# A change to a kernel

A Trainium2 kernel in Tile. Each change is traced through the code before it is run; then its result is given, and at the end why.

## The reference

~~~python
import jax, jax.numpy as jnp
from jax import lax
import numpy as np
D_MODEL = 1024
BATCH = 1
SEQ = 1024
DEPTH = 1
CHUNK = 64
MIX_WIDTH = D_MODEL
POOL_WIDTH = MIX_WIDTH // 2
POOL_WINDOWS = (2, 4, 8, 16)
POOL_GROUPS = len(POOL_WINDOWS)
POOL_GROUP_DIM = POOL_WIDTH // POOL_GROUPS
HGRN_WIDTH = MIX_WIDTH - POOL_WIDTH
HGRN_EXPAND = 128
HGRN_HEADS = HGRN_WIDTH // HGRN_EXPAND
HGRN_DK = HGRN_EXPAND
HGRN_DV = HGRN_WIDTH // HGRN_HEADS
IN_COLS = POOL_WIDTH + 4 * HGRN_WIDTH
D_FF = 2816
CONV_WIDTH = 3
LN_EPS = 1e-5
RMS_EPS = 1e-6
ALPHA = (2.0 * DEPTH) ** 0.25
BETA = (8.0 * DEPTH) ** -0.25
kernel_name = "hymba_pool_hgrn2_deepnorm_block"
def layer_norm(x, g, b):
    xf = x.astype(jnp.float32)
    mu = jnp.mean(xf, axis=-1, keepdims=True)
    var = jnp.mean(jnp.square(xf - mu), axis=-1, keepdims=True)
    y = (xf - mu) * lax.rsqrt(var + LN_EPS)
    return (y * g + b).astype(x.dtype)
def pool_mixer(xp, pool_w, pool_scale):
    B, T, _ = xp.shape
    xf = xp.astype(jnp.float32)
    cs0 = jnp.pad(jnp.cumsum(xf, axis=1), ((0, 0), (1, 0), (0, 0)))
    pos = jnp.arange(1, T + 1, dtype=jnp.float32)
    outs = []
    for gi, w in enumerate(POOL_WINDOWS):
        sl = slice(gi * POOL_GROUP_DIM, (gi + 1) * POOL_GROUP_DIM)
        c = cs0[..., sl]
        lagged = jnp.pad(c, ((0, 0), (w - 1, 0), (0, 0)))[:, :T]
        mean = (c[:, 1:] - lagged) / jnp.minimum(pos, float(w))[None, :, None]
        d = (mean - xf[..., sl]).astype(xp.dtype)
        outs.append(jnp.einsum('btc,cd->btd', d, pool_w[gi]))
    return jnp.concatenate(outs, axis=-1) * pool_scale
def hgrn2_mixer(q, f_pre, i, g, lb, gnorm_w):
    B, T, _ = q.shape
    nC = T // CHUNK
    H = HGRN_HEADS
    lbf = lb.astype(jnp.float32)
    forget = lbf + (1.0 - lbf) * jax.nn.sigmoid(f_pre.astype(jnp.float32))
    log_f = jnp.log(forget)
    k = 1.0 - forget
    qf = jax.nn.silu(q.astype(jnp.float32))
    def to_chunks(t, d):
        return t.astype(jnp.float32).reshape(B, nC, CHUNK, H, d).transpose(1, 0, 3, 2, 4)
    qh, lfh, kh = to_chunks(qf, HGRN_DK), to_chunks(log_f, HGRN_DK), to_chunks(k, HGRN_DK)
    vh = to_chunks(i, HGRN_DV)
    causal = jnp.tril(jnp.ones((CHUNK, CHUNK), dtype=bool))
    def step(S, inp):
        qc, lfc, kc, vc = inp
        b = jnp.cumsum(lfc, axis=2)
        diff = b[:, :, :, None, :] - b[:, :, None, :, :]
        decay = jnp.exp(jnp.where(causal[:, :, None], diff, -jnp.inf))
        scores = jnp.einsum('bhtd,bhsd,bhtsd->bhts', qc, kc, decay)
        o = jnp.einsum('bhts,bhse->bhte', scores, vc) \
            + jnp.einsum('bhtd,bhde->bhte', qc * jnp.exp(b), S)
        b_last = b[:, :, -1:, :]
        S = jnp.exp(b_last)[:, :, 0, :, None] * S \
            + jnp.einsum('bhsd,bhse->bhde', kc * jnp.exp(b_last - b), vc)
        return S, o
    S0 = jnp.zeros((B, H, HGRN_DK, HGRN_DV), jnp.float32)
    _, o = lax.scan(step, S0, (qh, lfh, kh, vh))
    o = o.transpose(1, 0, 3, 2, 4).reshape(B, T, H, HGRN_DV)
    o = o * lax.rsqrt(jnp.mean(jnp.square(o), axis=-1, keepdims=True) + RMS_EPS) * gnorm_w
    o = o * jax.nn.silu(g.astype(jnp.float32).reshape(B, T, H, HGRN_DV))
    return o.reshape(B, T, HGRN_WIDTH).astype(q.dtype)
def conv_gated_mlp(h, w_up, conv_w, conv_b, w_down):
    u = jnp.einsum('btd,df->btf', h, w_up)
    T = u.shape[1]
    up = jnp.pad(u, ((0, 0), (CONV_WIDTH - 1, 0), (0, 0)))
    uc = conv_b + sum(conv_w[j] * up[:, j:j + T] for j in range(CONV_WIDTH))
    a, v = jnp.split(uc, 2, axis=-1)
    return jnp.einsum('btf,fd->btd', jax.nn.gelu(a) * v, w_down)
def setup_inputs(seed: int = 0) -> dict:
    key = jax.random.key(seed)
    ks = jax.random.split(key, 16)
    n = jax.random.normal
    f32 = jnp.float32
    return {
        "x": n(ks[0], (BATCH, SEQ, D_MODEL), f32),
        "w_in": n(ks[1], (DEPTH, D_MODEL, IN_COLS), f32) * D_MODEL ** -0.5,
        "pool_w": n(ks[2], (DEPTH, POOL_GROUPS, POOL_GROUP_DIM, POOL_GROUP_DIM), f32) * POOL_GROUP_DIM ** -0.5,
        "pool_scale": 1.0 + 0.02 * n(ks[3], (DEPTH, POOL_WIDTH), f32),
        "hgrn_lb": n(ks[4], (DEPTH + 1, HGRN_WIDTH), f32),
        "hgrn_gnorm": 1.0 + 0.02 * n(ks[5], (DEPTH, HGRN_DV), f32),
        "w_out": n(ks[6], (DEPTH, MIX_WIDTH, D_MODEL), f32) * (MIX_WIDTH ** -0.5 * BETA),
        "ln1_g": 1.0 + 0.02 * n(ks[7], (DEPTH, D_MODEL), f32),
        "ln1_b": 0.02 * n(ks[8], (DEPTH, D_MODEL), f32),
        "w_up": n(ks[9], (DEPTH, D_MODEL, 2 * D_FF), f32) * D_MODEL ** -0.5,
        "conv_w": n(ks[10], (DEPTH, CONV_WIDTH, 2 * D_FF), f32) * CONV_WIDTH ** -0.5,
        "conv_b": 0.02 * n(ks[11], (DEPTH, 2 * D_FF), f32),
        "w_down": n(ks[12], (DEPTH, D_FF, D_MODEL), f32) * (D_FF ** -0.5 * BETA),
        "ln2_g": 1.0 + 0.02 * n(ks[13], (DEPTH, D_MODEL), f32),
        "ln2_b": 0.02 * n(ks[14], (DEPTH, D_MODEL), f32),
    }
def reference(x, w_in, pool_w, pool_scale, hgrn_lb, hgrn_gnorm, w_out, ln1_g, ln1_b,
              w_up, conv_w, conv_b, w_down, ln2_g, ln2_b):
    lb_all = jnp.cumsum(jax.nn.softmax(hgrn_lb.astype(jnp.float32), axis=0), axis=0)
    splits = [POOL_WIDTH, POOL_WIDTH + HGRN_WIDTH, POOL_WIDTH + 2 * HGRN_WIDTH,
              POOL_WIDTH + 3 * HGRN_WIDTH]
    h = x
    for l in range(DEPTH):
        proj = jnp.einsum('btd,dc->btc', h, w_in[l])
        xp, q, f_pre, i, g = jnp.split(proj, splits, axis=-1)
        y_a = pool_mixer(xp, pool_w[l], pool_scale[l])
        y_b = hgrn2_mixer(q, f_pre, i, g, lb_all[l], hgrn_gnorm[l])
        mix = jnp.einsum('btc,cd->btd', jnp.concatenate([y_a, y_b], axis=-1), w_out[l])
        h = layer_norm(ALPHA * h + mix, ln1_g[l], ln1_b[l])
        ffn = conv_gated_mlp(h, w_up[l], conv_w[l], conv_b[l], w_down[l])
        h = layer_norm(ALPHA * h + ffn, ln2_g[l], ln2_b[l])
    return h
_first_inputs = setup_inputs
def setup_inputs(seed=0):
    import zlib
    import numpy as np
    out = dict(_first_inputs(seed))
    spreads = {}
    factors = {'pool_scale': 8.0,
     'hgrn_lb': 2.865,
     'hgrn_gnorm': 8.0,
     'ln1_g': 2.728,
     'ln1_b': 2.846,
     'conv_b': 6.511,
     'ln2_g': 2.739,
     'ln2_b': 2.874}
    for name, (base, spread) in spreads.items():
        noise = np.random.default_rng([zlib.crc32(name.encode()), seed]).standard_normal(out[name].shape)
        drawn = base * np.exp(spread * noise) if base else spread * noise
        out[name] = __import__('jax').numpy.asarray(drawn.astype(out[name].dtype))
    for name, factor in factors.items():
        out[name] = (out[name] * factor).astype(out[name].dtype)
    return out
_narrow_inputs = setup_inputs
def setup_inputs(seed=0):
    out = dict(_narrow_inputs(seed))
    wider = {'pool_scale': 3.52, 'hgrn_gnorm': 4.19, 'ln2_g': 3.08, 'ln2_b': 3.08}
    for name, times in wider.items():
        mean = out[name].mean()
        out[name] = (mean + times * (out[name] - mean)).astype(out[name].dtype)
    return out
_drawn_inputs = setup_inputs
def setup_inputs(seed=0):
    import zlib
    import numpy as np
    out = dict(_drawn_inputs(seed))
    spreads = {}
    factors = {}
    for name, (base, spread) in spreads.items():
        noise = np.random.default_rng([zlib.crc32(name.encode()), seed]).standard_normal(out[name].shape)
        drawn = base * np.exp(spread * noise) if base else spread * noise
        out[name] = __import__('jax').numpy.asarray(drawn.astype(out[name].dtype))
    for name, factor in factors.items():
        out[name] = (out[name] * factor).astype(out[name].dtype)
    return out
~~~

## The kernel

This version passes the check below.

~~~python
from contextlib import ExitStack
import numpy as np
import concourse.bass as bass
import concourse.tile as tile
from concourse import mybir
from concourse._compat import with_exitstack
F32 = mybir.dt.float32
F32R = mybir.dt.float32r
U8 = mybir.dt.uint8
AF = mybir.ActivationFunctionType
ALU = mybir.AluOpType
AX = mybir.AxisListType
P = 128
T = 1024
D = 1024
KT = D // P
NH = 4
CW = 512
NC = T // P
NL = 7
DFF = 2816
NF = DFF // P
GRP = (2,) * 9 + (4,)
ALPHA = 2.0 ** 0.25
LN_EPS = 1e-5
RMS_EPS = 1e-6
PK_LB, PK_PS, PK_CW, PK_CB, PK_IC = 0, 8, 12, 12 + 6 * NF, 12 + 8 * NF
PK_GN = PK_IC + 64
PK_N = PK_GN + 1
SCRATCH = 1024
LEVEL_GAP = 4.0
@with_exitstack
def block_kernel(ctx: ExitStack, tc: tile.TileContext, x, xT, w_ct, w_i, pool_w, w_out, w_up, w_down, pk, rows, masks, ident, out):
    nc = tc.nc
    V, A, G, PE = nc.vector, nc.scalar, nc.gpsimd, nc.tensor
    const = ctx.enter_context(tc.tile_pool(name="const", bufs=1))
    lnp = ctx.enter_context(tc.tile_pool(name="lnp", bufs=1))
    small = ctx.enter_context(tc.tile_pool(name="small", bufs=4))
    rawp = ctx.enter_context(tc.tile_pool(name="rawp", bufs=3))
    big = ctx.enter_context(tc.tile_pool(name="big", bufs=1))
    wp = ctx.enter_context(tc.tile_pool(name="wp", bufs=5))
    ps = ctx.enter_context(tc.tile_pool(name="ps", bufs=4, space=bass.MemoryType.PSUM))
    def unit():
        return ps.tile([P, 1024], F32, tag="u", name="u")
    def raw(src, pieces=1):
        r = rawp.tile([P, 1024], F32, tag="raw", name="raw")
        c = 1024 // pieces
        for i in range(pieces):
            nc.sync.dma_start(out=r[:, i * c:(i + 1) * c], in_=src[:, i * c:(i + 1) * c])
        return r
    def split(r, h, l):
        A.activation(out=h, in_=r, func=AF.Copy)
        V.tensor_tensor(out=l, in0=r, in1=h.bitcast(F32), op=ALU.subtract)
    def wpair():
        return wp.tile([P, 1024], F32R, tag="wh", name="wh"), wp.tile([P, 1024], F32R, tag="wl", name="wl")
    def weight(src, pieces=1):
        r = raw(src, pieces)
        h, l = wpair()
        c = 1024 // pieces
        for i in range(pieces):
            s = slice(i * c, (i + 1) * c)
            split(r[:, s], h[:, s], l[:, s])
        return h, l
    halves = [slice(0, 512), slice(512, 1024)]
    def mm3(o, ah, al, bh, bl, start, stop):
        PE.matmul(o, lhsT=ah, rhs=bh, start=start, stop=False)
        PE.matmul(o, lhsT=ah, rhs=bl, start=False, stop=False)
        PE.matmul(o, lhsT=al, rhs=bh, start=False, stop=stop)
    clock = [0.0]
    sides = []
    def tick(us):
        clock[0] += us
    def side(gen):
        sides.append([clock[0], gen])
    def pump(drain=False):
        while True:
            due = [s for s in sides if drain or s[0] <= clock[0]]
            if not due:
                return
            s = min(due, key=lambda e: e[0])
            try:
                s[0] = max(s[0], clock[0]) + next(s[1])
            except StopIteration:
                sides.remove(s)
    pkt = const.tile([P, PK_N], F32, name="pkt")
    identt = const.tile([P, P], F32, name="identt")
    onest = const.tile([P, P], F32R, name="onest")
    maskt = const.tile([P, NL, 512], U8, name="maskt")
    lbt = const.tile([P, 2, NH], F32, name="lbt")
    epst = const.tile([P, 2], F32, name="epst")
    bh = big.tile([P, KT, T], F32R, name="bh")
    bl = big.tile([P, KT, T], F32R, name="bl")
    def load_x(k, pieces):
        r = rawp.tile([P, 1024], F32, tag="raw", name="rawx")
        c = 1024 // pieces
        for i in range(pieces):
            s = slice(i * c, (i + 1) * c)
            nc.sync.dma_start(out=r[:, s], in_=xT[k, :, s])
            split(r[:, s], bh[:, k, s], bl[:, k, s])
    hgp = tc.tile_pool(name="hgp", bufs=1)
    hg = hgp.__enter__()
    sets = [[hg.tile([P, 1024], F32, name=f"hg{i}_{j}") for j in range(5)] for i in range(2)]
    yo = [hg.tile([P, 1024], F32, name=f"yo{j}") for j in range(NH)]
    vt = [hg.tile([P, 2, CW], F32, name=f"vt{j}") for j in range(4)]
    def proj_c(u, w, k, n):
        ns = slice(n * 512, (n + 1) * 512)
        ks = slice(k * P, (k + 1) * P)
        mm3(u[:, ns], w[0][:, ks], w[1][:, ks], bh[:, k, ns], bl[:, k, ns], k == 0, k == KT - 1)
    def proj_tile(w, k_outer=False):
        u = unit()
        kn = [(k, n) for k in range(KT) for n in range(2)] if k_outer else [(k, n) for n in range(2) for k in range(KT)]
        for k, n in kn:
            proj_c(u, w, k, n)
            tick(0.65)
            pump()
        return u
    def proj_i(ws):
        for tp in range(4):
            u = unit()
            for hf in range(2):
                ts = slice((2 * tp + hf) * P, (2 * tp + hf + 1) * P)
                o = u[:, hf * 512:(hf + 1) * 512]
                for k in range(KT):
                    ks = slice((k % 2) * 512, (k % 2 + 1) * 512)
                    wh, wl = ws[k // 2]
                    mm3(o, bh[:, k, ts], bl[:, k, ts], wh[:, ks], wl[:, ks], k == 0, k == KT - 1)
                    tick(0.65)
                    pump()
            A.activation(out=vt[tp], in_=u.rearrange("p (a b) -> p a b", a=2), func=AF.Copy)
            done.add(("v", tp))
    done = set()
    def col(c):
        return c // 2 * P + c % 2 * 512
    def vchunk(c, hs):
        j = c // 2 + c % 2 * 4
        return vt[j // 2][:, j % 2, hs]
    def view(t, off, *dims):
        return bass.AP(tensor=t.tensor, offset=off, ap=[[1024, P], *dims])
    def natural(ap, e):
        v = ap.rearrange("p (q e t) -> p q e t", e=2, t=P)[:, :, e, :]
        return v[:, :, ::-1] if e else v
    def stored(ap, e):
        return ap[:, e * 512:(e + 1) * 512].rearrange("p (q t) -> p q t", t=P)
    def column_sums(v):
        h, l = wpair()
        split(v, h, l)
        yield 2.5
        u = unit()
        for n in range(2):
            PE.matmul(u[:, halves[n]], lhsT=onest, rhs=h[:, halves[n]], start=True, stop=False)
            PE.matmul(u[:, halves[n]], lhsT=onest, rhs=l[:, halves[n]], start=False, stop=True)
        tick(0.9)
        return u
    def hgrn_head(h, uf, uq):
        F, K, Q, QF, sc = sets[h % 2]
        A.activation(out=F, in_=uf, func=AF.Sigmoid)
        V.tensor_scalar(out=F, in0=F, scalar1=lbt[:, 1, h:h + 1], scalar2=lbt[:, 0, h:h + 1], op0=ALU.mult, op1=ALU.add)
        V.tensor_scalar(out=K, in0=F, scalar1=-1.0, scalar2=1.0, op0=ALU.mult, op1=ALU.add)
        A.activation(out=Q, in_=uq, func=AF.Sigmoid)
        V.tensor_tensor(out=Q, in0=uq, in1=Q, op=ALU.mult)
        V.tensor_tensor(out=QF, in0=Q, in1=F, op=ALU.mult)
        V.tensor_tensor(out=Q, in0=Q, in1=K, op=ALU.mult)
        G.memset(sc, 0.0)
        yield 5.0
        ud = yield from column_sums(Q)
        V.copy_predicated(out=sc.rearrange("p (o c) -> p o c", o=2),
                          mask=maskt[:, 0:1, :].broadcast_to([P, 2, 512]),
                          data=ud.rearrange("p (o c) -> p o c", o=2))
        for lv in range(NL):
            hh = 1 << lv
            nb = 256 // hh
            def first(t, run=1, n=None):
                return view(t, 0, [512 + hh, 2], [2 * hh, nb], [run, n or hh])
            def second(t, run=1, n=None):
                return view(t, hh, [512 - hh, 2], [2 * hh, nb], [run, n or hh])
            km = Q[:, halves[lv % 2]]
            A.activation(out=km.rearrange("p (b o t) -> p o b t", o=2, t=hh), in_=first(K), func=AF.Copy)
            yield 0.8
            ul = unit()
            for p in range(4):
                PE.matmul(ul[:, p * P:(p + 1) * P], lhsT=km[:, p * P:(p + 1) * P],
                          rhs=view(QF, p * P + hh, [2 * hh, 64 // hh], [512 - hh, 2], [1, hh]), start=True, stop=True)
            tick(0.9)
            V.tensor_tensor(out=first(K), in0=first(K), in1=second(F, 0), op=ALU.mult)
            V.tensor_tensor(out=second(QF), in0=second(QF), in1=first(F, 0), op=ALU.mult)
            o_t = "p (b o t) -> p o b t"
            V.copy_predicated(out=second(sc), mask=maskt[:, lv, :].rearrange(o_t, o=2, t=hh), data=ul[:, :512].rearrange(o_t, o=2, t=hh))
            V.tensor_tensor(out=view(F, 0, [512, 2], [2 * hh, nb]), in0=first(F, 1, 1).squeeze(3), in1=second(F, 1, 1).squeeze(3), op=ALU.mult)
            yield LEVEL_GAP
        while ("v", 3) not in done:
            yield 1.0
        hs = slice(h * P, (h + 1) * P)
        ut = unit()
        for c in range(NC - 1):
            PE.transpose(out=ut[:, c * P:(c + 1) * P], in_=K[:, col(c):col(c) + P], identity=identt)
        tick(1.0)
        KTr = Q
        A.activation(out=KTr[:, :7 * P], in_=ut[:, :7 * P], func=AF.Copy)
        yield 2.5
        up = unit()
        for c in range(NC - 1):
            PE.matmul(up[:, c * P:(c + 1) * P], lhsT=KTr[:, c * P:(c + 1) * P], rhs=vchunk(c, hs), start=True, stop=True)
        tick(1.5)
        S = K
        V.tensor_copy(out=S[:, 0:P], in_=up[:, 0:P])
        for c in range(1, NC - 1):
            cs = slice(c * P, (c + 1) * P)
            V.scalar_tensor_tensor(out=S[:, cs], in0=S[:, (c - 1) * P:c * P], scalar=F[:, col(c):col(c) + 1], in1=up[:, cs], op0=ALU.mult, op1=ALU.add)
        yield 4.0
        uo = unit()
        for c in range(NC):
            cs = slice(col(c), col(c) + P)
            PE.matmul(uo[:, cs], lhsT=vchunk(c, hs), rhs=sc[:, cs], start=True, stop=c == 0)
            if c:
                PE.matmul(uo[:, cs], lhsT=S[:, (c - 1) * P:c * P], rhs=QF[:, cs], start=False, stop=True)
        tick(3.3)
        sq = F
        A.activation(out=sq, in_=uo, func=AF.Square)
        us = yield from column_sums(sq)
        rs = Q
        A.activation(out=rs, in_=us, func=AF.Sqrt, scale=1.0 / P, bias=epst[:, 1:2])
        V.reciprocal(out=rs, in_=rs)
        V.scalar_tensor_tensor(out=yo[h], in0=uo, scalar=pkt[:, PK_GN:PK_GN + 1], in1=rs, op0=ALU.mult, op1=ALU.mult)
    def pool_group(g, u, bufs, y):
        b0, b1, b2 = bufs
        for e in range(2):
            A.activation(out=natural(b0, e), in_=stored(u, e), func=AF.Copy)
        cur = b0
        yield 1.0
        for i in range(g + 1):
            w = 1 << i
            nxt = b1 if i % 2 == 0 else b2
            V.tensor_tensor(out=nxt[:, w:], in0=cur[:, w:], in1=cur[:, :T - w], op=ALU.add)
            G.tensor_copy(out=nxt[:, :w], in_=cur[:, :w])
            cur = nxt
            yield 1.3
        w = 2 << g
        G.tensor_tensor(out=cur[:, :16], in0=cur[:, :16], in1=pkt[:, PK_IC + 16 * g:PK_IC + 16 * (g + 1)], op=ALU.mult)
        G.tensor_tensor(out=cur[:, :16], in0=cur[:, :16], in1=b0[:, :16], op=ALU.subtract)
        V.scalar_tensor_tensor(out=cur[:, 16:], in0=cur[:, 16:], scalar=1.0 / w, in1=b0[:, 16:], op0=ALU.mult, op1=ALU.subtract)
        yield 1.3
        dh, dl = wpair()
        split(cur, dh, dl)
        yield 3.0
        gs = slice(g * P, (g + 1) * P)
        u2 = unit()
        for n in range(2):
            ns = slice(n * 512, (n + 1) * 512)
            mm3(u2[:, ns], pwh[:, gs], pwl[:, gs], dh[:, ns], dl[:, ns], True, True)
        tick(1.3)
        A.activation(out=y, in_=u2, func=AF.Identity, scale=pkt[:, PK_PS + g:PK_PS + g + 1])
    w0 = weight(w_ct[0], 2)
    load_x(0, 2)
    w1 = weight(w_ct[1])
    load_x(1, 1)
    w2 = weight(w_ct[2])
    nc.sync.dma_start(out=pkt, in_=pk)
    u0, u1, u2 = unit(), unit(), unit()
    for k in range(KT):
        if k >= 2:
            load_x(k, 1)
        if k == KT - 1:
            wq1 = weight(w_ct[3])
        for u, w in ((u0, w0), (u1, w1), (u2, w2)):
            for n in range(2):
                proj_c(u, w, k, n)
    mraw = sets[1][0][:, :NL * P]
    nc.sync.dma_start(out=mraw, in_=masks)
    nc.sync.dma_start(out=identt, in_=ident)
    for lv in range(NL):
        G.tensor_copy(out=maskt[:, lv, :].rearrange("p (c t) -> p c t", t=P),
                      in_=mraw[:, lv * P:(lv + 1) * P].rearrange("p (o t) -> p o t", o=1).broadcast_to([P, 4, P]))
    ones = sets[1][1][:, :P]
    G.memset(ones, 1.0)
    A.activation(out=onest, in_=ones, func=AF.Copy)
    V.memset(epst[:, 0:1], -0.5)
    V.memset(epst[:, 1:2], RMS_EPS)
    l3 = pkt[:, PK_LB:PK_LB + 8].rearrange("p (r h) -> p r h", r=2)
    mx = small.tile([P, NH], F32, tag="mx", name="mx")
    ex = small.tile([P, 2, NH], F32, tag="ex", name="ex")
    V.tensor_tensor(out=mx, in0=l3[:, 0, :], in1=l3[:, 1, :], op=ALU.max)
    for r in range(2):
        V.tensor_tensor(out=ex[:, r, :], in0=l3[:, r, :], in1=mx, op=ALU.subtract)
    A.activation(out=ex, in_=ex, func=AF.Exp)
    V.tensor_tensor(out=mx, in0=ex[:, 0, :], in1=ex[:, 1, :], op=ALU.add)
    V.reciprocal(out=mx, in_=mx)
    V.tensor_tensor(out=lbt[:, 0, :], in0=ex[:, 0, :], in1=mx, op=ALU.mult)
    V.tensor_scalar(out=lbt[:, 1, :], in0=lbt[:, 0, :], scalar1=-1.0, scalar2=1.0, op0=ALU.mult, op1=ALU.add)
    side(hgrn_head(0, u0, u1))
    wi = [weight(w_i[j]) for j in range(4)]
    pump()
    uq1 = proj_tile(wq1)
    uf1 = u2
    side(hgrn_head(1, uf1, uq1))
    proj_i(wi)
    pwh, pwl = (hg.tile([P, 512], F32R, name=n) for n in ("pwh", "pwl"))
    rp = rawp.tile([P, 1024], F32, tag="raw", name="rawpw")
    nc.sync.dma_start(out=rp[:, :512], in_=pool_w)
    split(rp[:, :512], pwh, pwl)
    ya = [sets[0][3], sets[0][4], sets[1][3], sets[1][4]]
    pb = [hg.tile([P, 1024], F32, name=f"pb{j}") for j in range(3)]
    uf = None
    nxt = weight(w_ct[4])
    for j in range(4, 16):
        w = nxt
        if j < 15:
            nxt = weight(w_ct[j + 1])
        u = proj_tile(w, k_outer=j == 15)
        if j < 8:
            if j % 2 == 0:
                uf = u
            else:
                side(hgrn_head(j // 2, uf, u))
        elif j < 12:
            side(pool_group(11 - j, u, pb, ya[j - 8]))
        else:
            h = j - 12
            sg = pb[h % 3]
            A.activation(out=sg, in_=u, func=AF.Sigmoid)
            V.tensor_tensor(out=sg, in0=u, in1=sg, op=ALU.mult)
            V.tensor_tensor(out=yo[h], in0=yo[h], in1=sg, op=ALU.mult)
    pump(drain=True)
    for i, g in enumerate((3, 2, 1, 0)):
        split(ya[i], bh[:, g, :], bl[:, g, :])
    for h in range(NH):
        for e in range(2):
            split(stored(yo[h], e), natural(bh[:, 4 + h, :], e), natural(bl[:, 4 + h, :], e))
    hgp.__exit__(None, None, None)
    zp = ctx.enter_context(tc.tile_pool(name="zp", bufs=1, reuse_waits="tile"))
    z = [zp.tile([P, D], F32, name=f"z{t}") for t in range(NC)]
    def row(i, tag):
        r = lnp.tile([P, D], F32, tag=tag, name=f"row{i}")
        nc.sync.dma_start(out=r, in_=rows[i:i + 1, :].broadcast_to([P, D]))
        return r
    def rstd(mv):
        rs = small.tile([P, 1], F32, tag="rs", name="rs")
        G.tensor_scalar(out=rs, in0=mv[:, 1:2], scalar1=LN_EPS, scalar2=None, op0=ALU.add)
        G.tensor_tensor(out=rs, in0=rs, in1=epst[:, 0:1], op=ALU.pow)
        return rs
    def layer_norm(zt, gam, bet, st6, how, sink=None):
        mv = small.tile([P, 2], F32, tag="mv", name="mv")
        V.bn_aggr(out=mv, in_=st6.rearrange("p a b -> p (a b)"))
        rs = rstd(mv)
        parts = halves if how == "halves" else [slice(0, D)]
        for c in parts:
            V.scalar_tensor_tensor(out=zt[:, c], in0=zt[:, c], scalar=mv[:, 0:1], in1=gam[:, c], op0=ALU.subtract, op1=ALU.mult)
        for c in parts:
            V.scalar_tensor_tensor(out=zt[:, c], in0=zt[:, c], scalar=rs, in1=bet[:, c], op0=ALU.mult, op1=ALU.add)
            if sink is not None:
                nc.sync.dma_start(out=sink[:, c], in_=zt[:, c])
    def stats(zt, c, st6):
        V.bn_stats(out=st6[:, c.start // 512, :], in_=zt[:, c])
    w_rows = [None] * KT
    wop = tc.tile_pool(name="wop", bufs=1, side="right", reuse_waits="tile")
    wo_pool = wop.__enter__()
    def out_weight(k):
        if k < 5:
            return weight(w_out[k])
        r = raw(w_out[k])
        h, l = (wo_pool.tile([P, 1024], F32R, name=f"wo{n}{k}") for n in "hl")
        split(r, h, l)
        return h, l
    def out_proj(us, tl):
        for k in range(KT):
            if w_rows[k] is None:
                w_rows[k] = out_weight(k)
            wh, wl = w_rows[k]
            for u, t in zip(us, tl):
                ts = slice(t * P, (t + 1) * P)
                for n in range(2):
                    ns = slice(n * 512, (n + 1) * 512)
                    mm3(u[:, ns], bh[:, k, ts], bl[:, k, ts], wh[:, ns], wl[:, ns], k == 0, k == KT - 1)
    g1, b1_ = row(0, "g"), row(1, "b")
    def hidden(t):
        ut = unit()
        for k in range(KT):
            PE.transpose(out=ut[:, k * P:(k + 1) * P], in_=z[t][:, k * P:(k + 1) * P], identity=identt)
        ut3 = ut.rearrange("p (k t) -> p k t", t=P)
        ts = slice(t * P, (t + 1) * P)
        A.activation(out=bh[:, :, ts], in_=ut3, func=AF.Copy)
        V.tensor_tensor(out=bl[:, :, ts], in0=ut3, in1=bh[:, :, ts].bitcast(F32), op=ALU.subtract)
    late = []
    for tl in ((0, 1, 2), (3,), (4,), (5,), (6,), (7,)):
        us = [unit() for t in tl]
        out_proj(us, tl)
        for t in late:
            hidden(t)
        late = tl
        for u, t in zip(us, tl):
            xr = raw(x[t])
            V.scalar_tensor_tensor(out=z[t], in0=xr, scalar=ALPHA, in1=u, op0=ALU.mult, op1=ALU.add)
            st6 = small.tile([P, 2, 6], F32, tag="st6", name="st6")
            for c in halves:
                stats(z[t], c, st6)
            layer_norm(z[t], g1, b1_, st6, "whole")
    wop.__exit__(None, None, None)
    cvp = ctx.enter_context(tc.tile_pool(name="cvp", bufs=2, side="right", reuse_waits="tile"))
    gp = ctx.enter_context(tc.tile_pool(name="gp", bufs=5, side="right", reuse_waits="tile"))
    g2, b2 = row(2, "g"), row(3, "b")
    def up_mm(u, w, n):
        ns = slice(n * 512, (n + 1) * 512)
        for k in range(KT):
            ks = slice(k * P, (k + 1) * P)
            mm3(u[:, ns], w[0][:, ks], w[1][:, ks], bh[:, k, ns], bl[:, k, ns], k == 0, k == KT - 1)
    whole = [slice(0, T)]
    def conv(c, u, ft, part):
        cw = PK_CW + 3 * ft
        A.activation(out=c[:, part], in_=u[:, part], func=AF.Identity, scale=pkt[:, cw + 2:cw + 3], bias=pkt[:, PK_CB + ft:PK_CB + ft + 1])
        for j in (1, 0):
            o = slice(max(part.start, 2 - j), part.stop)
            i = slice(o.start - 2 + j, o.stop - 2 + j)
            V.scalar_tensor_tensor(out=c[:, o], in0=u[:, i], scalar=pkt[:, cw + j:cw + j + 1], in1=c[:, o], op0=ALU.mult, op1=ALU.add)
    def up_pair(f):
        wa, wv = weight(w_up[f]), weight(w_up[NF + f])
        ua, uv = unit(), unit()
        if f == 0:
            up_mm(ua, wa, 0)
            up_mm(uv, wv, 0)
            hidden(NC - 1)
            up_mm(ua, wa, 1)
            up_mm(uv, wv, 1)
        else:
            for u, w in ((ua, wa), (uv, wv)):
                for n in range(2):
                    up_mm(u, w, n)
        a, v = cvp.tile([P, T], F32, tag="ca", name="ca"), cvp.tile([P, T], F32, tag="cv", name="cv")
        gh, gl = gp.tile([P, T], F32R, tag="gh", name="gh"), gp.tile([P, T], F32R, tag="gl", name="gl")
        parts = halves if f == NF - 1 else whole
        for c in parts:
            conv(a, ua, f, c)
            A.activation(out=a[:, c], in_=a[:, c], func=AF.Gelu_apprx_tanh)
        for c in parts:
            conv(v, uv, NF + f, c)
            V.tensor_tensor(out=a[:, c], in0=a[:, c], in1=v[:, c], op=ALU.mult)
            split(a[:, c], gh[:, c], gl[:, c])
        return gh, gl
    def down(gi, fs, gs):
        ws = [weight(w_down[f]) for f in fs]
        for t in range(NC):
            ts = slice(t * P, (t + 1) * P)
            u = unit()
            for n in range(2):
                ns = slice(n * 512, (n + 1) * 512)
                for i, (gh, gl) in enumerate(gs):
                    mm3(u[:, ns], gh[:, ts], gl[:, ts], ws[i][0][:, ns], ws[i][1][:, ns], i == 0, i == len(gs) - 1)
            last = gi == len(GRP) - 1
            if not last:
                if gi == 0:
                    V.scalar_tensor_tensor(out=z[t], in0=z[t], scalar=ALPHA, in1=u, op0=ALU.mult, op1=ALU.add)
                else:
                    V.tensor_tensor(out=z[t], in0=u, in1=z[t], op=ALU.add)
                continue
            st6 = small.tile([P, 2, 6], F32, tag="st6", name="st6")
            for c in halves:
                V.tensor_tensor(out=z[t][:, c], in0=u[:, c], in1=z[t][:, c], op=ALU.add)
                stats(z[t], c, st6)
            layer_norm(z[t], g2, b2, st6, "whole" if t < NC - 1 else "halves", out[t * P:(t + 1) * P, :])
    f0 = 0
    pend = None
    for gi, n in enumerate(GRP):
        gs = []
        for i in range(n):
            gs.append(up_pair(f0 + i))
            if i == 0 and pend is not None:
                down(*pend)
        pend = (gi, list(range(f0, f0 + n)), gs)
        f0 += n
    down(*pend)
def _consts():
    s = np.arange(P)
    t = np.arange(P)
    masks = np.concatenate([s[:, None] // (1 << lv) == t[None, :] // (1 << lv) for lv in range(NL)], axis=1).astype(np.float32)
    ic = np.zeros((4, 16), np.float32)
    for g in range(4):
        ic[g] = 1.0 / np.minimum(np.arange(1, 17), 2 << g)
    return np.ascontiguousarray(masks), np.eye(P, dtype=np.float32), np.tile(ic.reshape(1, 64), (P, 1)).astype(np.float32)
def kernel(**inputs):
    import concourse.bacc as _bacc
    import concourse.tile as _tile
    from concourse import mybir as _mybir
    from concourse.bass_utils import run_bass_kernel_spmd as _run
    a = {k: np.asarray(v) for k, v in inputs.items()}
    x = a["x"][0]
    w_in = a["w_in"][0]
    def tiles(w):
        n = w.shape[1] // P
        return w.reshape(KT, P, n, P).transpose(2, 1, 0, 3).reshape(n, P, KT * P)
    wt = tiles(w_in)
    q0, f0 = 4, 8
    order = [f0, q0, f0 + 1, q0 + 1, f0 + 2, q0 + 2, f0 + 3, q0 + 3, 3, 2, 1, 0, 16, 17, 18, 19]
    w_i = w_in[:, 1536:1536 + CW].reshape(4, 2, P, CW).transpose(0, 2, 1, 3).reshape(4, P, 1024)
    chunks = np.arange(T).reshape(NC, P)
    order_t = np.concatenate([chunks[0::2].ravel(), chunks[1::2, ::-1].ravel()])
    masks, ident, ic = _consts()
    lb = a["hgrn_lb"].reshape(2, NH, P).transpose(2, 0, 1).reshape(P, 8)
    psc = a["pool_scale"][0].reshape(4, P).T
    cw = a["conv_w"][0].reshape(3, 2 * NF, P).transpose(2, 1, 0).reshape(P, 6 * NF)
    cb = a["conv_b"][0].reshape(2 * NF, P).T
    ins = {
        "x": x.reshape(NC, P, D),
        "xT": x.T[:, order_t].reshape(KT, P, T),
        "w_ct": wt[order],
        "w_i": w_i,
        "pool_w": a["pool_w"][0].transpose(1, 0, 2).reshape(P, 512),
        "w_out": a["w_out"][0].reshape(KT, P, D),
        "w_up": tiles(a["w_up"][0]),
        "w_down": a["w_down"][0].reshape(NF, P, D),
        "pk": np.concatenate([lb, psc, cw, cb, ic, a["hgrn_gnorm"][0].reshape(P, 1)], axis=1),
        "rows": np.concatenate([a["ln1_g"], a["ln1_b"], a["ln2_g"], a["ln2_b"]], axis=0),
        "masks": masks,
        "ident": ident,
    }
    nc = _bacc.Bacc("TRN2", target_bir_lowering=False, num_devices=1, dynamic_dma_scratch_size=SCRATCH)
    arrays, args = {}, []
    for name, v in ins.items():
        v = np.ascontiguousarray(v)
        arrays[f"in_{name}"] = v
        args.append(nc.dram_tensor(f"in_{name}", v.shape, _mybir.dt.from_np(v.dtype), kind="ExternalInput").ap())
    args.append(nc.dram_tensor("out_0", (T, D), F32, kind="ExternalOutput").ap())
    with _tile.TileContext(nc) as tc:
        block_kernel(tc, *args)
    r = _run(nc, [arrays], core_ids=[0])
    return r.results[0]["out_0"].reshape(1, T, D)
~~~

## The check

Each version is built for the chip and then run in the instruction-level simulator with its race detector on. The run must end, and the outputs must be finite and agree with the reference within bounds. A version can fail by a data race, a semaphore race, a deadlock, NaN or inf, wrong values, a read of memory that it has not written, or a refusal by the build. The simulator fills memory that was never written with NaN and refuses most reads of bytes that still belong to an earlier tile. Tile gives a tile its slot at its first write; tiles of one tag take their slots in the order in which the code first writes them, while other ready work may be reordered; a deadlock over slots is found when the kernel is built. The race detector takes semaphore waits and drains, with what follows from them, as order. Queue order serves between TensorE's matmuls and transposes, except in the row-tile case below; on another engine it does not order a compute instruction's write after an earlier compute instruction's read, whatever the distance. It also counts as data races, when nothing orders them, two engines on one PSUM bank and 32-partition quadrant, reads included; two matmuls from different row tiles of one tiling mode into one bank and quadrant; and two Pool instructions in which different Q7 cores both read or both write the same 16 partitions, the cores being counted from each operand's start partition. A wait on an engine's compute instruction covers its earlier compute instructions. Most reads of SBUF or PSUM bytes last written under another tensor's name are refused, padding included.

## Change 1, to the kernel above

~~~diff
--- before.py
+++ after.py
@@ -7,6 +7,7 @@
 F32 = mybir.dt.float32
 F32R = mybir.dt.float32r
 U8 = mybir.dt.uint8
+BF16 = mybir.dt.bfloat16
 AF = mybir.ActivationFunctionType
 ALU = mybir.AluOpType
 AX = mybir.AxisListType
@@ -28,7 +29,10 @@
 PK_GN = PK_IC + 64
 PK_N = PK_GN + 1
 SCRATCH = 1024
-LEVEL_GAP = 4.0
+SPLIT = 5
+SPREAD = (1,3,5)
+WARM = 8
+GAPS = (6, 0.8, 5, 2.5, 4.0, 2.5, 9)
 @with_exitstack
 def block_kernel(ctx: ExitStack, tc: tile.TileContext, x, xT, w_ct, w_i, pool_w, w_out, w_up, w_down, pk, rows, masks, ident, out):
     nc = tc.nc
@@ -61,7 +65,7 @@
             s = slice(i * c, (i + 1) * c)
             split(r[:, s], h[:, s], l[:, s])
         return h, l
-    halves = [slice(0, 512), slice(512, 1024)]
+    halves, whole = [slice(0, 512), slice(512, 1024)], slice(0, 1024)
     def mm3(o, ah, al, bh, bl, start, stop):
         PE.matmul(o, lhsT=ah, rhs=bh, start=start, stop=False)
         PE.matmul(o, lhsT=ah, rhs=bl, start=False, stop=False)
@@ -90,16 +94,10 @@
     epst = const.tile([P, 2], F32, name="epst")
     bh = big.tile([P, KT, T], F32R, name="bh")
     bl = big.tile([P, KT, T], F32R, name="bl")
-    def load_x(k, pieces):
-        r = rawp.tile([P, 1024], F32, tag="raw", name="rawx")
-        c = 1024 // pieces
-        for i in range(pieces):
-            s = slice(i * c, (i + 1) * c)
-            nc.sync.dma_start(out=r[:, s], in_=xT[k, :, s])
-            split(r[:, s], bh[:, k, s], bl[:, k, s])
     hgp = tc.tile_pool(name="hgp", bufs=1)
     hg = hgp.__enter__()
     sets = [[hg.tile([P, 1024], F32, name=f"hg{i}_{j}") for j in range(5)] for i in range(2)]
+    kmt = [lnp.tile([P, 1024], F32, tag=n, name=f"km{n}") for n in "gb"]
     yo = [hg.tile([P, 1024], F32, name=f"yo{j}") for j in range(NH)]
     vt = [hg.tile([P, 2, CW], F32, name=f"vt{j}") for j in range(4)]
     def proj_c(u, w, k, n):
@@ -141,10 +139,12 @@
         return v[:, :, ::-1] if e else v
     def stored(ap, e):
         return ap[:, e * 512:(e + 1) * 512].rearrange("p (q t) -> p q t", t=P)
-    def column_sums(v):
+    def sums_split(v):
         h, l = wpair()
         split(v, h, l)
-        yield 2.5
+        return h, l
+    def sums(hl):
+        h, l = hl
         u = unit()
         for n in range(2):
             PE.matmul(u[:, halves[n]], lhsT=onest, rhs=h[:, halves[n]], start=True, stop=False)
@@ -161,11 +161,7 @@
         V.tensor_tensor(out=QF, in0=Q, in1=F, op=ALU.mult)
         V.tensor_tensor(out=Q, in0=Q, in1=K, op=ALU.mult)
         G.memset(sc, 0.0)
-        yield 5.0
-        ud = yield from column_sums(Q)
-        V.copy_predicated(out=sc.rearrange("p (o c) -> p o c", o=2),
-                          mask=maskt[:, 0:1, :].broadcast_to([P, 2, 512]),
-                          data=ud.rearrange("p (o c) -> p o c", o=2))
+        yield GAPS[0] if h else GAPS[6]
         for lv in range(NL):
             hh = 1 << lv
             nb = 256 // hh
@@ -173,20 +169,27 @@
                 return view(t, 0, [512 + hh, 2], [2 * hh, nb], [run, n or hh])
             def second(t, run=1, n=None):
                 return view(t, hh, [512 - hh, 2], [2 * hh, nb], [run, n or hh])
-            km = Q[:, halves[lv % 2]]
+            km = kmt[h % 2][:, halves[lv % 2]]
             A.activation(out=km.rearrange("p (b o t) -> p o b t", o=2, t=hh), in_=first(K), func=AF.Copy)
-            yield 0.8
+            yield GAPS[1]
             ul = unit()
             for p in range(4):
                 PE.matmul(ul[:, p * P:(p + 1) * P], lhsT=km[:, p * P:(p + 1) * P],
                           rhs=view(QF, p * P + hh, [2 * hh, 64 // hh], [512 - hh, 2], [1, hh]), start=True, stop=True)
             tick(0.9)
+            if lv == 0:
+                diag = sums_split(Q)
+            if lv == 2:
+                ud = sums(diag)
+                V.copy_predicated(out=sc.rearrange("p (o c) -> p o c", o=2),
+                                  mask=maskt[:, 0:1, :].broadcast_to([P, 2, 512]),
+                                  data=ud.rearrange("p (o c) -> p o c", o=2))
             V.tensor_tensor(out=first(K), in0=first(K), in1=second(F, 0), op=ALU.mult)
             V.tensor_tensor(out=second(QF), in0=second(QF), in1=first(F, 0), op=ALU.mult)
             o_t = "p (b o t) -> p o b t"
             V.copy_predicated(out=second(sc), mask=maskt[:, lv, :].rearrange(o_t, o=2, t=hh), data=ul[:, :512].rearrange(o_t, o=2, t=hh))
             V.tensor_tensor(out=view(F, 0, [512, 2], [2 * hh, nb]), in0=first(F, 1, 1).squeeze(3), in1=second(F, 1, 1).squeeze(3), op=ALU.mult)
-            yield LEVEL_GAP
+            yield GAPS[2]
         while ("v", 3) not in done:
             yield 1.0
         hs = slice(h * P, (h + 1) * P)
@@ -196,7 +199,7 @@
         tick(1.0)
         KTr = Q
         A.activation(out=KTr[:, :7 * P], in_=ut[:, :7 * P], func=AF.Copy)
-        yield 2.5
+        yield GAPS[3]
         up = unit()
         for c in range(NC - 1):
             PE.matmul(up[:, c * P:(c + 1) * P], lhsT=KTr[:, c * P:(c + 1) * P], rhs=vchunk(c, hs), start=True, stop=True)
@@ -206,7 +209,7 @@
         for c in range(1, NC - 1):
             cs = slice(c * P, (c + 1) * P)
             V.scalar_tensor_tensor(out=S[:, cs], in0=S[:, (c - 1) * P:c * P], scalar=F[:, col(c):col(c) + 1], in1=up[:, cs], op0=ALU.mult, op1=ALU.add)
-        yield 4.0
+        yield GAPS[4]
         uo = unit()
         for c in range(NC):
             cs = slice(col(c), col(c) + P)
@@ -216,10 +219,15 @@
         tick(3.3)
         sq = F
         A.activation(out=sq, in_=uo, func=AF.Square)
-        us = yield from column_sums(sq)
+        sp = sums_split(sq)
+        yield GAPS[5]
+        us = sums(sp)
         rs = Q
         A.activation(out=rs, in_=us, func=AF.Sqrt, scale=1.0 / P, bias=epst[:, 1:2])
-        V.reciprocal(out=rs, in_=rs)
+        for i in range(4):
+            c = slice(i * 256, (i + 1) * 256)
+            V.reciprocal(out=rs[:, c], in_=rs[:, c])
+            yield 2.0
         V.scalar_tensor_tensor(out=yo[h], in0=uo, scalar=pkt[:, PK_GN:PK_GN + 1], in1=rs, op0=ALU.mult, op1=ALU.mult)
     def pool_group(g, u, bufs, y):
         b0, b1, b2 = bufs
@@ -249,21 +257,42 @@
             mm3(u2[:, ns], pwh[:, gs], pwl[:, gs], dh[:, ns], dl[:, ns], True, True)
         tick(1.3)
         A.activation(out=y, in_=u2, func=AF.Identity, scale=pkt[:, PK_PS + g:PK_PS + g + 1])
-    w0 = weight(w_ct[0], 2)
-    load_x(0, 2)
-    w1 = weight(w_ct[1])
-    load_x(1, 1)
-    w2 = weight(w_ct[2])
-    nc.sync.dma_start(out=pkt, in_=pk)
-    u0, u1, u2 = unit(), unit(), unit()
+    warm = const.tile([P, 512], BF16, name="warm")
+    V.memset(warm, 0.0)
+    uw = unit()
+    for i in range(WARM):
+        PE.matmul(uw[:, :512], lhsT=warm[:, :P], rhs=warm, start=True, stop=True)
+    stage = sets[0] + sets[1][2:]
+    first, rest = slice(0, P), slice(P, 1024)
+    ws = [wpair() for j in range(3)]
+    def load(src, r, h, l, c, q=nc.sync):
+        q.dma_start(out=r[:, c], in_=src[:, c])
+        split(r[:, c], h[:, c], l[:, c])
+    def load_w(j, c, q=nc.sync):
+        load(w_ct[j], stage[j], *ws[j], c, q)
+    def load_x(k, c):
+        load(xT[k], stage[3 + k % 5], bh[:, k, :], bl[:, k, :], c)
+    load_w(0, first, nc.scalar)
+    load_x(0, halves[0])
+    load_x(0, halves[1])
+    load_w(1, first)
+    load_w(2, first)
+    load_w(0, rest)
+    load_x(1, whole)
+    load_w(1, rest)
+    load_w(2, rest)
+    us = [unit() for j in range(3)]
     for k in range(KT):
         if k >= 2:
-            load_x(k, 1)
+            load_x(k, whole)
+        if k == KT - 2:
+            nc.sync.dma_start(out=pkt, in_=pk)
         if k == KT - 1:
             wq1 = weight(w_ct[3])
-        for u, w in ((u0, w0), (u1, w1), (u2, w2)):
+        for u, w in zip(us, ws):
             for n in range(2):
                 proj_c(u, w, k, n)
+    u0, u1, u2 = us
     mraw = sets[1][0][:, :NL * P]
     nc.sync.dma_start(out=mraw, in_=masks)
     nc.sync.dma_start(out=identt, in_=ident)
@@ -300,11 +329,11 @@
     ya = [sets[0][3], sets[0][4], sets[1][3], sets[1][4]]
     pb = [hg.tile([P, 1024], F32, name=f"pb{j}") for j in range(3)]
     uf = None
-    nxt = weight(w_ct[4])
+    ahead = [weight(w_ct[4])]
     for j in range(4, 16):
-        w = nxt
-        if j < 15:
-            nxt = weight(w_ct[j + 1])
+        while len(ahead) < 3 and j + len(ahead) < 16:
+            ahead.append(weight(w_ct[j + len(ahead)]))
+        w = ahead.pop(0)
         u = proj_tile(w, k_outer=j == 15)
         if j < 8:
             if j % 2 == 0:
@@ -337,10 +366,25 @@
         G.tensor_scalar(out=rs, in0=mv[:, 1:2], scalar1=LN_EPS, scalar2=None, op0=ALU.add)
         G.tensor_tensor(out=rs, in0=rs, in1=epst[:, 0:1], op=ALU.pow)
         return rs
-    def layer_norm(zt, gam, bet, st6, how, sink=None):
+    late_shift = []
+    def layer_norm(zt, gam, bet, st6, how, sink=None, last=False):
         mv = small.tile([P, 2], F32, tag="mv", name="mv")
         V.bn_aggr(out=mv, in_=st6.rearrange("p a b -> p (a b)"))
         rs = rstd(mv)
+        while late_shift:
+            late_shift.pop()()
+        if how == "spread":
+            V.scalar_tensor_tensor(out=zt, in0=zt, scalar=mv[:, 0:1], in1=gam, op0=ALU.subtract, op1=ALU.mult)
+            A.activation(out=zt, in_=zt, func=AF.Identity, scale=rs)
+            def shift(c):
+                G.tensor_tensor(out=zt[:, c], in0=zt[:, c], in1=bet[:, c], op=ALU.add)
+                nc.sync.dma_start(out=sink[:, c], in_=zt[:, c])
+            if last:
+                shift(halves[0])
+                late_shift.append(lambda: shift(halves[1]))
+            else:
+                shift(whole)
+            return
         parts = halves if how == "halves" else [slice(0, D)]
         for c in parts:
             V.scalar_tensor_tensor(out=zt[:, c], in0=zt[:, c], scalar=mv[:, 0:1], in1=gam[:, c], op0=ALU.subtract, op1=ALU.mult)
@@ -402,7 +446,6 @@
         for k in range(KT):
             ks = slice(k * P, (k + 1) * P)
             mm3(u[:, ns], w[0][:, ks], w[1][:, ks], bh[:, k, ns], bl[:, k, ns], k == 0, k == KT - 1)
-    whole = [slice(0, T)]
     def conv(c, u, ft, part):
         cw = PK_CW + 3 * ft
         A.activation(out=c[:, part], in_=u[:, part], func=AF.Identity, scale=pkt[:, cw + 2:cw + 3], bias=pkt[:, PK_CB + ft:PK_CB + ft + 1])
@@ -425,7 +468,7 @@
                     up_mm(u, w, n)
         a, v = cvp.tile([P, T], F32, tag="ca", name="ca"), cvp.tile([P, T], F32, tag="cv", name="cv")
         gh, gl = gp.tile([P, T], F32R, tag="gh", name="gh"), gp.tile([P, T], F32R, tag="gl", name="gl")
-        parts = halves if f == NF - 1 else whole
+        parts = halves if f == NF - 1 else [whole]
         for c in parts:
             conv(a, ua, f, c)
             A.activation(out=a[:, c], in_=a[:, c], func=AF.Gelu_apprx_tanh)
@@ -438,23 +481,27 @@
         ws = [weight(w_down[f]) for f in fs]
         for t in range(NC):
             ts = slice(t * P, (t + 1) * P)
-            u = unit()
-            for n in range(2):
-                ns = slice(n * 512, (n + 1) * 512)
+            last = gi == len(GRP) - 1
+            st6 = small.tile([P, 2, 6], F32, tag="st6", name="st6") if last else None
+            us = [unit(), unit()] if last and t >= SPLIT else [unit()] * 2
+            def drain(u, c):
+                V.tensor_tensor(out=z[t][:, c], in0=u[:, c], in1=z[t][:, c], op=ALU.add)
+                stats(z[t], c, st6)
+            for u, c in zip(us, halves):
                 for i, (gh, gl) in enumerate(gs):
-                    mm3(u[:, ns], gh[:, ts], gl[:, ts], ws[i][0][:, ns], ws[i][1][:, ns], i == 0, i == len(gs) - 1)
-            last = gi == len(GRP) - 1
+                    mm3(u[:, c], gh[:, ts], gl[:, ts], ws[i][0][:, c], ws[i][1][:, c], i == 0, i == len(gs) - 1)
+                if last and t >= SPLIT:
+                    drain(u, c)
             if not last:
                 if gi == 0:
                     V.scalar_tensor_tensor(out=z[t], in0=z[t], scalar=ALPHA, in1=u, op0=ALU.mult, op1=ALU.add)
                 else:
                     V.tensor_tensor(out=z[t], in0=u, in1=z[t], op=ALU.add)
                 continue
-            st6 = small.tile([P, 2, 6], F32, tag="st6", name="st6")
-            for c in halves:
-                V.tensor_tensor(out=z[t][:, c], in0=u[:, c], in1=z[t][:, c], op=ALU.add)
-                stats(z[t], c, st6)
-            layer_norm(z[t], g2, b2, st6, "whole" if t < NC - 1 else "halves", out[t * P:(t + 1) * P, :])
+            if t < SPLIT:
+                for c in halves:
+                    drain(u, c)
+            layer_norm(z[t], g2, b2, st6, "spread" if t in SPREAD else "whole" if t < NC - 1 else "halves", out[t * P:(t + 1) * P, :], t == NC - 2)
     f0 = 0
     pend = None
     for gi, n in enumerate(GRP):
~~~

### Trace

**Step 1. The hunks in order.**
- Constants: `BF16`; `LEVEL_GAP = 4.0` becomes `GAPS = (6, 0.8, 5, 2.5, 4.0, 2.5, 9)`; plus `SPLIT`, `SPREAD`, `WARM`.
- `whole` becomes one slice. The old `load_x` goes.
- `kmt`: two [128,1024] fp32 tiles in `lnp`, tags g and b.
- `column_sums` is split into `sums_split` and `sums`. The diagonal is split at level 0 and summed at level 2. `km` moves out of Q.
- Head: new yields, and the reciprocal runs in four pieces with `yield 2.0`.
- Start: `warm` tile, unit `uw`, staging in `sets`, `ws` held as three wpairs.
- Projection loop: weights kept three deep in `ahead`.
- `layer_norm`: "spread" path and `late_shift`. `down`: two units per tile for t >= 5, and `drain`.

**Step 2. Space.** Per partition in bytes: const 6720 (warm adds 1024), lnp 8192, small 768, rawp 12288, big 65536, wp 40960, hgp 90112. The sum is 224576. The limit is 229376 less 1024 scratch, so about 228,000, and it fits. Later zp (32768) with cvp and gp (16384 + 40960) again makes 90112. `kmt` shares the g and b slots with `row(0, "g")`, which is first written after it.

**Step 3. Does the late diagonal overwrite level results?** A level writes a column at position b·2hh+hh+t only in the partitions of the sibling block b·2hh.., and the odd chunks mirror this. The diagonal has partition equal to position, so the two sets are disjoint. Q is untouched until `KTr = Q`, because `km` now lives in `kmt`. The values hold.

**Step 4. Start.** `stage` has 8 tiles: 0-2 for weights, 3 + k%5 for x. `mraw` and `ones` use sets[1][0] and [1], outside `stage`. `load_w` covers 0:128 and 128:1024, so every byte is written before `proj_c`. `uw` plus three units makes four PSUM slots of two banks, which is 8. `warm` is set before its matmuls.

**Step 5. Can wp (5 slots) deadlock?** After `wi`, wq1 and four wi are live. Head 0's first level step falls on the 16th projection matmul group of wq1, its last reader, so diag0 gets a slot. diag1 follows at group 27 with wi0-3 and diag0 live. It waits for head 0's level 2 matmuls, which need nothing from diag1 and can go ahead as ready work. No cycle.

**Step 6. PSUM units.** The clock puts the end of proj_i at 66.4. In tile j=4 heads 1 and 0 both hold `uo`, with the projection unit and one `us`: four. Tile j=4 ends at 90.2. In j=5 the set is uf, uq, uo1, uo0, again four, and both heads finish at 90.85 and 91.5. At level 2 `ul` and `ud` are both live, but neither release needs a unit later than these two.

**Step 7. What else shares the head buffers?** `ya = [sets[0][3], sets[0][4], sets[1][3], sets[1][4]]`. Index 3 is QF and index 4 is sc. The pool group of j=8 writes `y` = sets[0][3], which is head 2's QF. Only the emission order from `clock` keeps that write after `rhs=QF[:, cs]` in head 2. Tile tracks dependencies in the order of the code's instructions, so it would preserve a wrong order faithfully. Do the new gaps keep the order?

**Step 8. The old order, by the clock.** Zero is the start of j=6. Head 2 starts at 0.65, splits at 5.85 and reaches the sums at 8.45. Its `ul` steps come at 9.35, 14.8, 20.25, 25.7, 31.15, 36.45 and 42.15. Then ut at 46.55, up at 49.5, `uo` at 53.85. Pool group 3 is queued at 39.3, splits at about 49.5, and its last step is due at 54.0. `uo` comes first, by a few tenths, so the old order is right.

**Step 9. The new order.** j=6 starts at 100.6, and head 2's first step is at 101.25. With `GAPS[0]` = 6 and `GAPS[2]` = 5:
- km steps fall at 107.75, 114.5, 121.25, 127.6, 133.95, 140.3 and 147.55.
- The last `ul` is at 148.85, so the next step is due at 153.85.

Pool group 3 is queued at 138.1. It copies at 138.75, and its four additions come at 140.3, 142.5, 143.8 and 145.1. The mean is at 147.55 and the split at 149.75, so the last step is due at 152.75. At clock 153.25 the pump takes it: `A.activation(out=y, in_=u2, ...)` writes sets[0][3]. Head 2 has not done even `ut`; its `uo` needs a further 2.5 + 4.0.

**Step 10. Does rounding decide this?** Without any rounding head 2 needs 6 + 7·5.8 + 2.5 + 4 = 53.1 from its first step to `uo`. The pool write comes about 52 after that same step. With the pump's 0.65 grid the head is later by some 7 more. The finding stands.

**Step 11. Effect.** Head 2's `uo` takes the pool output of group 3 as its decayed queries in `PE.matmul(uo[:, cs], lhsT=S..., rhs=QF[:, cs])` for c = 1..7. The bytes are written and finite, and under the same tensor name. Tile orders the write before the read, so there is no race. The RMS normalisation keeps the result finite, but 128 mix channels are wrong for most rows.

**Step 12. The tail.** `SPREAD` is (1,3,5) and the `last` flag is t == 6, so `late_shift` stays empty. `scale=rs` is a [128,1] pointer. The GpSimd add touches only SBUF. For t >= 5 each unit holds one half and is drained at once.

**Step 13. Weighing.** The riskiest places for a build failure, the wp and PSUM slots, close without a cycle. The emission order of head 2 against pool group 3 is inverted on every schedule, since it is fixed while the code is traced. The forecast is finite but wrong values.

Verdict before the run: it gives wrong values (chance of passing: 6 in 100).

### Result

The version gave wrong values.

~~~text
output 0 (1, 1024, 1024): relative error 3.559e-01 (under 2e-2 is asked for); farthest at (0, 554, 474): -3.19071888923645 for 2.7999260425567627
~~~

## Trying a fix

Step 9 found it: pool group 3 overwrites sets[0][3] before head 2 reads QF, which fits the relative error 3.559e-01. Head 3 shares sets[1][3] and sets[1][4] with groups 1 and 0, so every group must wait for its head's uo matmuls.

~~~diff
--- before.py
+++ after.py
@@ -218,4 +218,5 @@
                 PE.matmul(uo[:, cs], lhsT=S[:, (c - 1) * P:c * P], rhs=QF[:, cs], start=False, stop=True)
         tick(3.3)
+        done.add(("o", h))
         sq = F
         A.activation(out=sq, in_=uo, func=AF.Square)
@@ -251,4 +252,6 @@
         split(cur, dh, dl)
         yield 3.0
+        while ("o", 3 - g // 2) not in done:
+            yield 1.0
         gs = slice(g * P, (g + 1) * P)
         u2 = unit()
~~~

Groups 3 and 2 now wait for head 2, groups 1 and 0 for head 3, before taking u2, so QF and sc are read first. The pb tiles are free after the split. At most two dh pairs wait beside three weights in wp's five slots; the current projection's matmuls free one without needing them. Head 3 should end near clock 202, before yo[3] is gated after 210. A slot cycle or a second hidden value fault remains possible. Chance of passing: 85 in 100.

The patched version passed the check.

The pass confirms that the guards restore the emission order; the patched version was not run on a chip. It cures the fault and keeps the change, but waiting groups hold their `dh`, `dl` pairs longer. "must wait" is too strong, since separate `y` buffers would serve too if space were freed for them, and no run tested the guard of groups 2, 1 and 0 alone. The gating of `yo[h]` for j >= 12 and the reuse of `pb` still rest on `clock` alone.

## Why change 1 failed

The deciding rule follows from how the code is traced: Tile orders accesses as they are emitted, so it keeps a wrong order faithfully, and `clock` with `sides` fixes that order while the code is traced. In the first kernel the same lines were protected by a few tenths only: `uo` was emitted at 53.85 and the pool step was due at 54.0, counted from the start of j=6. A chip would compute the same wrong values (not run).

The trace in hindsight. Steps 7 to 9 decided it, and the passing run bears them out. Recounting the scheduler gives the same 147.55 for the last `km`, 148.85, 152.75 and 153.25, and the space total of 224576 holds. One number is off: step 8, "splits at about 49.5". The split was due at 49.5, but head 2's `up` step ran first and moved the clock, so it was emitted at 51.0; the due time 54.0 and the conclusion stand. The first result already showed that the build and the run end, which closes the doubts of steps 2, 5 and 6 about space and slots. The patched version passed with only these guards added, so the check found no second fault outside the reuses that they cover.

To carry over. When a change alters delays in a trace-time scheduler of generators, recount the emission order of every pair that reuses one buffer. Tile protects only the order in which the code is traced, so a reuse kept apart by a few tenths of a modelled clock is better kept by an explicit condition or given a buffer of its own.
